# A change to a kernel

A Trainium2 kernel in raw Bass. Each change is traced through the code before it is run; then its result is given, and at the end why.

## The inputs

From the reference program:

~~~python
D_MODEL = 1024
BATCH = 1
SEQ = 512
DEPTH = 2
DEC_BATCH = 1
DEC_SEQ = 32
PAST_LEN = 256
CHUNK = 64
HEAD_DIM = 64
H_A = 8
H_B = 4
H_C = 16
D_A = H_A * HEAD_DIM
D_B = H_B * 2 * HEAD_DIM
D_C = H_C * HEAD_DIM
IN_AB = 3 * D_A + 3 * D_B
IN_C = 3 * D_C + H_C
A_LEFT_CHUNKS = 8
A_PAST = A_LEFT_CHUNKS * CHUNK
A_BAND = A_PAST + CHUNK
REL_CLIP = 128
D_FF = 2816
N_SUB = 3
MACARON_W = 0.5
Q_BLOCK = 128
EPS = 1e-6
NEG_INF = -1e30
FORGET_BIAS_INIT = 3.0
ATTN_SCALE = HEAD_DIM ** -0.5
kernel_name = 'hybrid_chunk_stream_encoder_step'
_drawn_inputs = setup_inputs
def setup_inputs(seed: int = 0) -> dict:
    key = jax.random.key(seed)
    ks = jax.random.split(key, 32)
    n_even = (DEPTH + 1) // 2
    n_odd = DEPTH // 2
    a_win = min(A_PAST, PAST_LEN)
    def nrm(k, shape, s):
        return jax.random.normal(k, shape, jnp.float32) * s
    return {
        'x_prompt': nrm(ks[0], (BATCH, SEQ, D_MODEL), 1.0),
        'x_sample': nrm(ks[1], (DEC_BATCH, DEC_SEQ, D_MODEL), 1.0),
        'c_prompt': nrm(ks[2], (BATCH, D_MODEL), 1.0),
        'c_sample': nrm(ks[3], (DEC_BATCH, D_MODEL), 1.0),
        'cache_a_k': nrm(ks[4], (n_even, DEC_BATCH, a_win, H_A, HEAD_DIM), 1.0),
        'cache_a_v': nrm(ks[5], (n_even, DEC_BATCH, a_win, H_A, HEAD_DIM), 1.0),
        'cache_b_k': nrm(ks[6], (n_even, DEC_BATCH, PAST_LEN, H_B, 2 * HEAD_DIM), 1.0),
        'cache_b_v': nrm(ks[7], (n_even, DEC_BATCH, PAST_LEN, H_B, 2 * HEAD_DIM), 1.0),
        'cache_c_k': nrm(ks[8], (n_odd, DEC_BATCH, PAST_LEN, H_C, HEAD_DIM), 1.0),
        'cache_c_v': nrm(ks[9], (n_odd, DEC_BATCH, PAST_LEN, H_C, HEAD_DIM), 1.0),
        'cache_c_logf': jax.nn.log_sigmoid(FORGET_BIAS_INIT + nrm(ks[10], (n_odd, DEC_BATCH, PAST_LEN, H_C), 1.0)),
        'w_ada': nrm(ks[11], (DEPTH, D_MODEL, 3 * N_SUB * D_MODEL), 0.1 * D_MODEL ** -0.5),
        'b_ada': nrm(ks[12], (DEPTH, 3 * N_SUB * D_MODEL), 0.02),
        'norm_pre': 1.0 + nrm(ks[13], (DEPTH, N_SUB, D_MODEL), 0.05),
        'norm_post': 1.0 + nrm(ks[14], (DEPTH, N_SUB, D_MODEL), 0.05),
        'ffn_w_gate': nrm(ks[15], (DEPTH, 2, D_MODEL, D_FF), D_MODEL ** -0.5),
        'ffn_w_up': nrm(ks[16], (DEPTH, 2, D_MODEL, D_FF), D_MODEL ** -0.5),
        'ffn_w_down': nrm(ks[17], (DEPTH, 2, D_FF, D_MODEL), D_FF ** -0.5),
        'w_in_ab': nrm(ks[18], (n_even, D_MODEL, IN_AB), D_MODEL ** -0.5),
        'w_out_ab': nrm(ks[19], (n_even, D_A + D_B, D_MODEL), (D_A + D_B) ** -0.5),
        'relpos_a': nrm(ks[20], (n_even, H_A, 2 * REL_CLIP + 1), 0.2),
        'lambda_b': nrm(ks[21], (n_even, 4, HEAD_DIM), 0.1),
        'subln_b': 1.0 + nrm(ks[22], (n_even, 2 * HEAD_DIM), 0.05),
        'w_in_c': nrm(ks[23], (n_odd, D_MODEL, IN_C), D_MODEL ** -0.5),
        'b_f': FORGET_BIAS_INIT + nrm(ks[24], (n_odd, H_C), 0.5),
        'w_out_c': nrm(ks[25], (n_odd, D_C, D_MODEL), D_C ** -0.5),
    }
def setup_inputs(seed=0):
    import zlib
    import numpy as np
    out = dict(_drawn_inputs(seed))
    spreads = {}
    factors = {'relpos_a': 2.927}
    for name, (base, spread) in spreads.items():
        noise = np.random.default_rng([zlib.crc32(name.encode()), seed]).standard_normal(out[name].shape)
        drawn = base * np.exp(spread * noise) if base else spread * noise
        out[name] = __import__('jax').numpy.asarray(drawn.astype(out[name].dtype))
    for name, factor in factors.items():
        out[name] = (out[name] * factor).astype(out[name].dtype)
    return out
~~~

## The kernel

This version passes the check below. Parts that the changes do not touch are left out, as marked.

~~~python
from contextlib import ExitStack
import numpy as np
import concourse.bass as bass
from concourse import mybir
F32 = mybir.dt.float32
F32R = mybir.dt.float32r
I32 = mybir.dt.int32
ALU = mybir.AluOpType
ACT = mybir.ActivationFunctionType
AX = mybir.AxisListType
P = 128
DM = 1024
KT = DM // P
SEQ, DEC, PAST = 512, 32, 256
TOK = SEQ + DEC
# ... lines 16 to 18 left out
FT = D_FF // P
DK = FT // 2
# ... lines 21 to 26 left out
PSLOTS = 4
# ... lines 28 to 30 left out
NRAW, NHL = 4, 2
KIND = ["ffn", "ab", "ffn", "ffn", "c", "ffn"]
JOB = 512
JOB_U = 4
JOBS = 2 * 9 * DM // JOB
# ... lines 36 to 44 stand in the diff
LIN_STEPS = 12
class Stream:
    def __init__(self):
        self.units = []
        self.used = [0] * NRAW
# ... lines 50 to 52 left out
    def add(self, name, n, split=True, ring=NRAW):
        self.first[name] = len(self.units)
        for k in range(n):
            slot = k % ring if ring != NRAW else (self.start + k) % NRAW
            prev = self.last[slot]
            self.used[slot] += 1
# ... lines 59 to 64 left out
def plan():
    s = Stream()
    s.add("ada_start", JOB_U * FIRST_JOBS, split=False)
    for j, kind in enumerate(KIND):
        if kind == "ffn":
            for seg, job in enumerate((True, False)):
                for t in range(GU_TRIPS[j][seg]):
                    for name in TRIP[job]:
                        s.add(f"gu{j}_{seg}_{t}_{name}", 1, split=not name.startswith("ada"))
            s.add(f"out{j}", 2 * KT)
        else:
            if kind == "c":
                s.add("forget", 1)
            s.add(f"qkv{j}", 3 * KT, ring=3)
            s.add(f"out{j}", KT)
        if j + 1 < NSUB:
            s.add(f"gap{j}", JOB_U * GAP_JOBS, split=False)
    return s
def unit_at(s, run, k, i=None, step=0, count=1):
    n = (s.first[run] if isinstance(run, str) else run) + k
    def prev_split(m):
        idx = s.units[m][2]
# ... lines 87 to 98 stand in the diff
    di = us[1][2] - us[0][2] if count > 1 and idx is not None else 0
# ... lines 100 to 109 stand in the diff
    return unit_at(s, first, 0, i, len(trip), GU_TRIPS[j][seg] - 1)
def program(nc, ins, outs):
    (x_prompt, x_sample, c_prompt, c_sample, ca_k, ca_v, cb_k, cb_v, cc_k, cc_v, cc_logf,
     w_ada, b_ada, norm_pre, norm_post, ffn_wg, ffn_wu, ffn_wd, w_in_ab, w_out_ab, relpos,
     lambda_b, subln_b, w_in_c, b_f, w_out_c) = ins
    (y_p, y_s, pa_k, pa_v, pb_k, pb_v, pc_k, pc_v, pc_lf, sa_k, sa_v, sb_k, sb_v, sc_k, sc_v, sc_lf) = outs
    ws = plan()
    def colblocks(w):
        return w.rearrange("(k p) (f n) -> f p k n", p=P, n=P)
    ada_d = [w_ada[l].rearrange("(u k p) (c n) -> c u p k n", p=P, n=JOB, k=2) for l in range(2)]
    mod_dram = nc.dram_tensor("mod_rows", (2, JOBS * JOB), F32, kind="Internal").ap()
# ... lines 121 to 142 left out
    with ExitStack() as ctx:
        def sem(name):
            return ctx.enter_context(nc.semaphore(name))
        cursor = [((nc.sbuf_base + 63) // 64) * 64]
        def sb_at(name, shape, dt, offset):
            return nc.alloc_sbuf_tensor_at(name, shape, dt, offset=offset)
        def size(shape):
            return int(np.prod(shape[1:])) * 4
        def sb(name, shape, dt=F32):
            t = sb_at(name, shape, dt, cursor[0])
            cursor[0] += (size(shape) + 31) // 32 * 32
            return t
        raw = sb("raw", [P, NRAW, DK, P])
        w_hi = sb("w_hi", [P, NHL, DK, P], F32R)
        w_lo = sb("w_lo", [P, NHL, DK, P], F32R)
        x = sb("x", [P, KT, TOK])
        h_at = cursor[0]
        h_hi = sb("h_hi", [P, KT, TOK], F32R)
        h_lo = sb("h_lo", [P, KT, TOK], F32R)
# ... lines 162 to 170 stand in the diff
        warm = sb("warm", [P, NSUB])
        silu_c = sb("silu_c", [P, KT, 2])
        mod_out = sb("mod_out", [2, JOB])
        mod_in = sb("mod_in", [48, P])
# ... lines 175 to 188 left out
        act_hi = sb("act_hi", [P, FT, TOK], F32R)
# ... lines 190 to 200 left out
        cursor[0] = union
# ... lines 202 to 220 left out
        cursor[0] = mixer_top
# ... lines 222 to 224 left out
        clf_nat = sb("clf_nat", [P, 2, 16])
        bf_col = sb("bf_col", [16, 1])
        logf = sb("logf", [16, TOK])
        decay = sb("decay", [16, SEQ + PAST + DEC])
# ... lines 229 to 233 left out
        ones16 = sb_at("ones16", [16, TOK], F32, mixer_top + 4 * 2176)
        lin = ctx.enter_context(nc.psum_tensor("lin", [P, 4, 512], F32))
        ps_s = ctx.enter_context(nc.psum_tensor("ps_s", [P, 2, 512], F32))
        ps_t = ctx.enter_context(nc.psum_tensor("ps_t", [P, 512], F32))
# ... lines 238 to 250 left out
        raw_in = [sem(f"raw_in{k}") for k in range(NRAW)]
        unit_done = sem("unit_done")
        hi_done = sem("hi_done")
        hi_half = sem("hi_half")
        lo_done = sem("lo_done")
# ... lines 256 to 264 left out
        prod_done = sem("prod_done")
        act_hi_done = sem("act_hi_done")
# ... lines 267 to 276 left out
        t_done = sem("t_done")
        t_done_p = sem("t_done_p")
        h_done_p = sem("h_done_p")
        h_done = sem("h_done")
# ... lines 281 to 286 stand in the diff
        mod_turned = sem("mod_turned")
        coef = sem("coef")
        kv_evac = sem("kv_evac")
        tr_ps = sem("tr_ps")
# ... lines 291 to 318 left out
        fl_done = sem("fl_done")
# ... lines 320 to 359 left out
        class Stage:
# ... lines 361 to 374 left out
            def ev(self):
                return off[self.kind]["ev"] + 3 * self.st + 6 * self.ii
# ... lines 377 to 381 left out
            def unit(self, k):
                run = "qkv1" if self.kind == "ab" else "qkv4"
                if self.i is None:
                    return unit_at(ws, run, 3 * self.st + k)
                return unit_at(ws, run, 3 * self.st + k, self.i, 6, self.trips)
        def stages(eng, kind, emit, after_first=None):
            emit(Stage(kind, 0))
            if after_first is not None:
# ... lines 390 to 393 left out
            emit(Stage(kind, 7))
            emit(Stage(kind, 8))
        def settle(eng):
            eng.sem_inc(settled, 1)
# ... lines 398 to 407 stand in the diff
            found = []
            for s in range(STEPS + 2):
                if st.new is not None and s in (5, 9, 12):
                    found.append((s, "turn"))
                j = s - lag
                if st.att is not None and 0 <= j < 10 and (st.att != "b" or j % 2):
                    found.append((s, "probs"))
            return found
        def ffn_index(j):
            return KIND[:j].count("ffn")
        def segments(eng, j, emit):
            for seg, n in enumerate(GU_TRIPS[j]):
                if n:
                    t0 = GU_TRIPS[j][0] * seg
                    loop(eng, n - 1, lambda i, seg=seg, t0=t0: emit(seg, i, t0, False))
                    emit(seg, n - 1, t0, True)
        def after_up(w_split, j, seg, i, a, last):
# ... lines 425 to 431 stand in the diff
                w_split(unit_at(ws, f"out{j}", 0), DK)
        def first_of(j):
            return first_gu(j) if KIND[j] == "ffn" else unit_at(ws, "forget" if KIND[j] == "c" else f"qkv{j}", 0)
        def first_gu(j):
            seg = 0 if GU_TRIPS[j][0] else 1
            return unit_at(ws, f"gu{j}_{seg}_0_gate0", 0)
        def next_down(j, i, a):
            return unit_at(ws, f"out{j}", 2 * a + 2, i, 4, KT // 2 - 1)
        def by_vector(n):
            return n > QT and (n - QT) % 2 == 0
        def copies_to(n):
            return sum(by_vector(q) == by_vector(n) for q in range(n + 1))
        def keys(t):
# ... lines 445 to 461 stand in the diff
            sp.dma_start(c_rows[8:16, :], c_sample.rearrange("g (k p) -> (g k) p", p=P)).then_inc(const_in, 16)
            for k, src in enumerate((norm_pre, norm_post)):
                sp.dma_start(norm_rows[48 * k:48 * k + 48, :],
                             src.rearrange("l s (k p) -> (l s k) p", p=P)).then_inc(const_in, 16)
            for l in range(2):
                sp.dma_start(ada_rows[:, l, :], b_ada[l].rearrange("(f p) -> f p", p=P)).then_inc(const_in, 16)
            sp.dma_start(x_nat[:, 0:QT, :], x_prompt[0].rearrange("(t q) n -> q t n", q=P)).then_inc(x_in, 16)
            sp.dma_start(x_nat[0:DEC, QT, :], x_sample[0]).then_inc(x_in, 16)
            for n in range(FIRST_JOBS):
                for k in range(JOB_U):
                    load_ada(unit_at(ws, "ada_start", JOB_U * n + k), 0, n, k)
            for j, kind in enumerate(KIND):
                if kind == "ffn":
                    for seg, n in enumerate(GU_TRIPS[j]):
# ... lines 476 to 509 left out
                if j + 1 < NSUB:
                    for k in range(JOB_U * GAP_JOBS):
                        if j == 0 and k == JOB_U:
                            sp.wait_ge(rel_dram, 32)
                            sp.wait_ge(mean_done, 2)
                            for hd in range(8):
                                src = bass.AP(rel_scratch.tensor, 384 * P * hd + P - 1, [[384 - 1, P], [1, 2 * P]])
                                sp.dma_start(rel_bias[:, hd, :], src).then_inc(rel_loaded, 16)
                        layer, job = divmod(GAP_JOB0[j] + k // JOB_U, JOBS // 2)
                        load_ada(unit_at(ws, f"gap{j}", k), layer, job, k % JOB_U)
            for n in range(2 * (QT + 1)):
                a, t = divmod(n, QT + 1)
                c = slice(a * SEQ, a * SEQ + DM // 2)
                sp.wait_ge(nat_v if by_vector(n) else nat_a, copies_to(n))
                if t < QT:
                    sp.dma_start(y_p[0, t * P:(t + 1) * P, c], x_nat[:, t, c]).then_inc(stored, 16)
                else:
                    sp.dma_start(y_s[0, :, c], x_nat[0:DEC, t, c]).then_inc(stored, 16)
            sp.wait_ge(stored, 32 * (QT + 1))
            for par in range(2):
                sp.wait_ge(kv_stored[par], 64 * 8)
            sp.wait_ge(lf_stored, 32)
        @block.gpsimd
        def _(pool):
            nc.gpsimd.memset(ident[:], 0.0).then_inc(pool_const, 1)
# ... lines 535 to 548 left out
            def store_job(job):
                pool.wait_ge(job_copied, job + 1)
                settle(pool)
                pool.dma_start(mod_dram[:, bass.ds(job * JOB, JOB)], mod_out[:, :]).then_inc(job_stored, 16)
# ... lines 553 to 561 left out
            def post_norm(j):
                pool.wait_ge(rstd_done, 2 * j + 2)
                pool.wait_ge(y_copied, 1 + 8 * (j + 1))
                for m in POOL_Y:
                    nc.gpsimd.tensor_tensor(y[:, m, :], y[:, m, :], rstd[:], ALU.mult).then_inc(y_norm_p, 1)
            def pre_norm(j):
                pool.wait_ge(rstd_done, 2 * j + 1)
                pool.wait_ge(coef, coef_ready[j])
                for m in sorted(POOL_X + POOL_H):
                    if m in POOL_X:
                        pool.wait_ge(h_lo_done, 8 * j + m - 3)
                        nc.gpsimd.tensor_tensor(slot4(m), x[:, m, :], rstd[:], ALU.mult).then_inc(t_done_p, 1)
# ... lines 574 to 629 left out
            pool.dma_start(clf_nat[:], cc_logf[0, 0].rearrange("(t q) h -> q t h", q=P)).then_inc(fl_in, 16)
            pool.dma_start(bf_col[:], b_f.rearrange("a h -> h a")).then_inc(fl_in, 16)
            pool.wait_ge(fl_done, FL_DECAY)
            pool.dma_start(dec_scratch[:, :], decay[:]).then_inc(fl_dram, 16)
# ... lines 634 to 642 left out
        def _(pe):
            def products(u, out, k, moving_hi, moving_lo, first, last):
                hl = u["hl"]
# ... lines 646 to 652 left out
            def unit(u, out, tiles, hi, lo, k0=0, first=True, last=True, gradual=None):
                pe.wait_ge(lo_done, u["idx"] + 1)
                for k in range(tiles):
                    if gradual is not None:
# ... lines 657 to 659 left out
                m.then_inc(unit_done, 1)
            def ada_unit(u, k, job, out=ps_t[0:2, :]):
                if k == 0 and job >= FIRST_JOBS:
                    pe.wait_ge(job_copied, job)
                pe.wait_ge(raw_in[u["slot"]], u["landed"])
                w = raw[:, u["slot"], 0:KT, :].rearrange("p (k a) n -> p k (a n)", k=2)
                for t in range(2):
# ... lines 667 to 672 stand in the diff
                    q = 2 * (JOB // P * n + b)
                    m = nc.tensor.transpose(ps_o[:, q:q + 2], mod_out[:, b * P:(b + 1) * P], ident[0:2, 0:2])
                m.then_inc(mod_turned if n == FIRST_JOBS - 1 else first_turned, 1)
            def turn_mod(j):
                pe.wait_ge(mod_loaded, 32 * (j + 1))
                n = 48 if j + 1 < NSUB else 16
                nc.tensor.transpose(ps_o[:, 0:n], mod_in[0:n, :], ident[0:n, 0:n]).then_inc(mod_turned, 1)
            def mean(src, first, last):
                for a in range(2):
                    m = nc.tensor.matmul(ps_s[:, a, 0:HALF], mean_w[:], src[:, a * HALF:(a + 1) * HALF],
# ... lines 683 to 704 left out
            nc.tensor.transpose(ps_s[:, 0, 16:112], norm_rows[:], ident[0:96, 0:96]).then_inc(const_tr, 1)
            nc.tensor.transpose(ps_s[:, 1, 0:72], ada_rows[:, 0, :], ident[0:72, 0:72])
            nc.tensor.transpose(ps_s[:, 1, 72:144], ada_rows[:, 1, :], ident[0:72, 0:72]).then_inc(const_tr, 1)
            pe.wait_ge(x_in, 32)
            for m in range(KT):
# ... lines 710 to 713 left out
                nc.tensor.transpose(lin[:, 2 * (m % 2) + 1, 0:DEC], x_nat[0:DEC, QT, m * P:(m + 1) * P],
                                    ident[0:DEC, 0:DEC]).then_inc(xt_ps, 1)
# ... lines 716 to 725 left out
            def stage(st):
# ... lines 727 to 730 left out
                def lin_chunk(s, half):
# ... lines 732 to 734 left out
                    if part == 0 and half == 0:
                        pe.wait_ge(lo_done, u["idx"] + 1)
                        if k == 2 or st.st > 0:
                            pe.wait_ge(kv_evac, evs + (0, -1, 1)[k])
                        elif k == 1 and st.kind == "c":
                            pe.wait_ge(fl_done, 1)
                    kt = 2 * part + half
                    if st.st == 0 and k == 0 and st.i is None and (st.kind == "ab"):
                        pe.wait_ge(h_lo_done, 8 + kt + 1)
                    m = products(u, out, kt, h_hi[:, kt, :], h_lo[:, kt, :], kt == 0, kt == KT - 1)
                    if kt == KT - 1:
# ... lines 746 to 755 stand in the diff
                    elif step == 9:
                        pe.wait_ge(kv_evac, evs + 2)
                        src = vT[:, :]
                    n = tr_plan(st).index((step, "turn"))
                    wait_tr(base + n)
                    if step in (5, 9):
                        for t in range(QT):
                            m = nc.tensor.transpose(ps_t[:, t * P:(t + 1) * P], src[:, t * P:(t + 1) * P], ident[:])
                    else:
                        pe.wait_ge(cache_k[new], 16 * (st.same_new + 1))
                        nc.tensor.transpose(ps_t[0:DEC, 0:P], kT[:, new, SEQ:TOK], ident[:])
                        nc.tensor.transpose(ps_t[0:DEC, P:2 * P], vT[:, SEQ:TOK], ident[:])
                        for c in range(2):
                            m = nc.tensor.transpose(ps_t[:, (2 + c) * P:(3 + c) * P], ck_nat[:, new, c, :], ident[:])
# ... lines 770 to 793 left out
                def transpose_probs(j, q):
                    t = order[j][0]
                    slot = (j - 1 if att == "b" else j) % PSLOTS
# ... lines 797 to 836 left out
                def turn_out(q):
# ... lines 838 to 841 left out
                    nc.tensor.transpose(ps_o[:, (2 + q % 2) * P:(2 + q % 2) * P + r], o_nat[0:r, q % 2, :],
                                        ident[0:r, 0:r]).then_inc(ot_ps, 1)
# ... lines 844 to 862 left out
            for j, kind in enumerate(KIND):
                if kind == "ffn":
                    def gu(seg, i, t0, j=j, first=False):
                        base = FT * ffn_index(j)
                        for name in TRIP[seg == 0]:
# ... lines 868 to 874 stand in the diff
                            pe.wait_ge(prod_done if up else gate_read, base + f)
                            unit(u, int(up), KT, h_hi, h_lo, gradual=8 * j if first and name == "gate0" else None)
                    n_job, n_plain = GU_TRIPS[j]
                    gu(0 if n_job else 1, 0, 0, first=True)
# ... lines 879 to 888 left out
                    def down(i, j=j):
                        for k in range(4):
                            m = 2 * i + k // 2
                            if k % 2 == 0:
                                pe.wait_ge(y_copied, 1 + 8 * j + m - 1)
                            unit(unit_at(ws, f"out{j}", k, i, 4, KT // 2), k // 2, DK, act_hi, act_lo,
                                 k0=DK * (k % 2), first=k % 2 == 0, last=k % 2 == 1)
                    loop(pe, KT // 2, down)
# ... lines 897 to 906 stand in the diff
                        for t in range(QT + 1):
                            m = nc.tensor.transpose(ps_s[0:rows(t), 0, 16 * t:16 * t + 16],
                                                    logf[:, t * P:t * P + rows(t)], ident[0:16, 0:16])
                        m.then_inc(fl_ps, 1)
                        for t in range(QT + 1):
                            t0 = t * P if t < QT else SEQ + PAST
                            m = nc.tensor.transpose(ps_s[0:rows(t), 1, 16 * t:16 * t + 16],
                                                    decay[:, t0:t0 + rows(t)], ident[0:16, 0:16])
# ... lines 915 to 917 left out
                    if kind == "ab":
                        for hd in range(4):
# ... lines 920 to 925 left out
                            nc.tensor.transpose(ps_s[:, 1, 0:DEC], b_nat[0:DEC, hd, QT, :],
                                                ident[0:DEC, 0:DEC]).then_inc(ot_ps, 1)
# ... lines 928 to 949 left out
        def _(act):
            def w_split(u, tiles):
                act.wait_ge(raw_in[u["slot"]], u["landed"])
                act.wait_ge(unit_done, u["hl_free"])
                nc.scalar.activation(w_hi[:, u["hl"], 0:tiles, :], raw[:, u["slot"], 0:tiles, :], ACT.Copy)\
                    .then_inc(hi_done, 1)
            def half_split(u, half, halves):
                if half == 0:
                    act.wait_ge(raw_in[u["slot"]], u["landed"])
                    act.wait_ge(unit_done, u["hl_free"])
# ... lines 960 to 962 left out
            def std(n):
# ... lines 964 to 966 left out
                nc.scalar.activation(two(rstd[:]), ps_s[:, :, 0:HALF], ACT.Sqrt, bias=eps[:, 0:1]).then_inc(std_done, 1)
# ... lines 968 to 978 left out
            def hidden(j):
                own = KT - len(POOL_H)
                act.wait_ge(coef, coef_ready[j])
                for m in range(KT):
# ... lines 983 to 995 left out
                    nc.scalar.activation(h_hi[:, m, :], h, ACT.Copy).then_inc(h_hi_done, 1)
            def square_out(j, m, a, u):
                act.wait_ge(unit_done, u["n"] + 1)
                act.wait_ge(sq_added, 8 * j + 1 + m - 1)
                nc.scalar.activation(two(work[:, a, :]), pair(a), ACT.Square).then_inc(sq_done, 1)
            def copy_job(u, job):
                act.wait_ge(unit_done, u["n"] + 1)
                if isinstance(job, int) and job < FIRST_JOBS:
                    act.wait_ge(first_turned, job)
                else:
                    act.wait_ge(job_stored, 16 * (job - FIRST_JOBS))
                    act.wait_ge(mod_turned, 1)
                src = start_bank(job) if isinstance(job, int) and job < FIRST_JOBS else ps_t[0:2, :]
                nc.scalar.activation(mod_out[:, :], src, ACT.Copy).then_inc(job_copied, 1)
# ... lines 1010 to 1012 left out
            nc.scalar.activation(silu_c[:].rearrange("p k g -> p g k"),
                                 ps_s[:, 0, 0:16].rearrange("p (g k) -> p g k", g=2), ACT.Silu).then_inc(silu_c_done, 1)
# ... lines 1015 to 1023 left out
            def stage(st):
# ... lines 1025 to 1027 left out
                def evac(k):
                    u = st.unit(k)
                    act.wait_ge(unit_done, u["n"] + 1)
# ... lines 1031 to 1033 left out
                def empty_turn(step):
                    n = plan_t.index((step, "turn"))
                    act.wait_ge(tr_ps, st.at("tr") + n + 1)
                    if step in (5, 9):
# ... lines 1038 to 1040 left out
                        nc.scalar.activation(dst, ps_t[:, :], ACT.Copy).then_inc(tr_out, 1)
                    else:
                        nc.scalar.activation(k_nat[0:DEC, st.new, QT, :], ps_t[0:DEC, 0:P], ACT.Copy)
                        nc.scalar.activation(v_nat[0:DEC, st.new, QT, :], ps_t[0:DEC, P:2 * P], ACT.Copy)
                        nc.scalar.activation(ckT[:, st.new, :], ps_t[:, 2 * P:4 * P], ACT.Copy).then_inc(tr_out, 1)
                def empty_probs(j, q, lag):
# ... lines 1047 to 1050 left out
                    if t < QT:
                        nc.scalar.activation(probsT[:, q % 2, 0:t + 1, :].rearrange("p b n -> p (b n)"),
                                             ps_t[:, 0:(t + 1) * P], ACT.Copy).then_inc(tr_out, 1)
# ... lines 1054 to 1065 left out
                def out_hi(q):
# ... lines 1067 to 1069 left out
                    nc.scalar.activation(o_hi[:, st.tile_of(-1), t * P:t * P + r],
                                         ps_o[:, (2 + q % 2) * P:(2 + q % 2) * P + r], ACT.Copy).then_inc(o_hi_done, 1)
# ... lines 1072 to 1100 left out
            for j, kind in enumerate(KIND):
                if kind == "ffn":
                    base = FT * ffn_index(j)
# ... lines 1104 to 1108 left out
                    def gu(seg, i, t0, last, j=j, base=base):
                        for a in range(2):
                            f = 2 * (i + t0) + a
                            w_split(gu_unit(ws, j, seg, f"up{a}", i), KT)
# ... lines 1113 to 1122 stand in the diff
                    def down(i, last=False, j=j):
                        for a in range(2):
                            w_split(unit_at(ws, f"out{j}", 2 * a + 1, i, 4, KT // 2 - 1), DK)
                            if not (last and a == 1):
                                w_split(next_down(j, i, a), DK)
                            square_out(j, 2 * i + a, a, unit_at(ws, f"out{j}", 2 * a + 1, i, 4, KT // 2 - 1))
                    with act.Fori(0, KT // 2 - 1) as i:
                        down(i)
                    warm_sqrt(j)
                    down(KT // 2 - 1, last=True)
# ... lines 1133 to 1138 stand in the diff
                        nc.scalar.activation(l_t[:], u_t[:], ACT.Ln).then_inc(fl_act, 1)
                    def empty_forget():
                        for n, (dst, k) in enumerate(((lf_nat, 0), (dqT, 1))):
                            act.wait_ge(fl_ps, 2 + n)
                            nc.scalar.activation(dst[:, 0:QT, :], ps_s[:, k, 0:64].rearrange("p (t h) -> p t h", h=16),
                                                 ACT.Copy).then_inc(fl_act, 1)
                            nc.scalar.activation(dst[0:DEC, QT, :], ps_s[0:DEC, k, 64:80], ACT.Copy).then_inc(fl_act, 1)
                    stages(act, kind, stage, empty_forget if kind == "c" else None)
                    if kind == "ab":
# ... lines 1148 to 1151 left out
                        for hd in range(4):
                            act.wait_ge(ot_ps, 20 + 2 * hd + 1)
                            nc.scalar.activation(o_hi[:, 4 + hd, 0:SEQ], ps_s[:, 0, :], ACT.Copy).then_inc(o_hi_done, 1)
# ... lines 1155 to 1177 left out
        def _(dve):
            def w_split(u, tiles):
                dve.wait_ge(hi_done, u["idx"] + 1)
                nc.vector.tensor_tensor(w_lo[:, u["hl"], 0:tiles, :], raw[:, u["slot"], 0:tiles, :],
                                        w_hi[:, u["hl"], 0:tiles, :].bitcast(F32), ALU.subtract).then_inc(lo_done, 1)
            def half_split(u, half, halves):
                dve.wait_ge(*((hi_done, u["idx"] + 1) if half else (hi_half, halves + 1)))
                t = slice(4 * half, 4 * half + 4)
                i = nc.vector.tensor_tensor(w_lo[:, u["hl"], t, :], raw[:, u["slot"], t, :],
                                            w_hi[:, u["hl"], t, :].bitcast(F32), ALU.subtract)
                if half:
                    i.then_inc(lo_done, 1)
            coef_n = [0]
            def step(ins):
# ... lines 1192 to 1197 stand in the diff
            def gain(a, j):
                return norms[:, a, j, :].rearrange("p (k o) -> p k o", o=1).broadcast_to([P, KT, 2])
            def coef_in(j):
                dve.wait_ge(mod_turned, j + 1)
                dve.wait_ge(h_hi_done, 8 * j)
                src = mod_ps[:, 8:24, :] if j > 0 else mod_ps0
                step(nc.vector.tensor_tensor(co_tmp[:], src, bias(j, 0, 16), ALU.add))
                step(nc.vector.tensor_copy(co_shift[:], co_tmp[:, 0:KT, :]))
                step(nc.vector.scalar_tensor_tensor(co_scale[:], co_tmp[:, KT:2 * KT, :], 1.0, gain(0, j), ALU.add, ALU.mult))
                assert coef_n[0] == coef_ready[j], (j, coef_n[0], coef_ready[j])
# ... lines 1208 to 1219 left out
            def pre_norm(j):
                if j > 0:
                    inverse(2 * j + 1)
                for m in range(KT + 1):
                    if m == 1 and j > 0:
                        w_split(first_of(j), KT)
                    if m < KT and m not in POOL_X:
                        if m >= 4:
                            dve.wait_ge(h_lo_done, 8 * j + m - 3)
                        nc.vector.tensor_tensor(slot4(m), x[:, m, :], rstd[:], ALU.mult).then_inc(t_done, 1)
# ... lines 1230 to 1233 left out
            def post_norm(j):
# ... lines 1235 to 1237 left out
                for m in range(KT + 1):
                    if m < KT and m not in POOL_Y:
                        nc.vector.tensor_tensor(y[:, m, :], y[:, m, :], rstd[:], ALU.mult).then_inc(y_norm, 1)
# ... lines 1241 to 1249 left out
            def take_out(j, m, a, last):
                dve.wait_ge(sq_done, sq_base[j] + m + 1)
                nc.vector.tensor_copy(two(y[:, m, :]), pair(a)).then_inc(y_copied, 1)
                if not last:
                    dve.wait_ge(sq_added, 8 * j + 1 + m)
                    nc.vector.tensor_tensor(sq_sum[:], sq_sum[:], work[:, a, :], ALU.add).then_inc(sq_added, 1)
            dve.wait_ge(silu_c_done, 1)
            nc.vector.tensor_copy(norms[:].rearrange("p a s k -> p (a s k)"), ps_s[:, 0, 16:112]).then_inc(vec_const, 1)
            dve.wait_ge(const_tr, 2)
            nc.vector.tensor_copy(ada_b[:].rearrange("p l f -> p (l f)"), ps_s[:, 1, 0:144]).then_inc(vec_const, 1)
            dve.wait_ge(vec_const, 2)
            for m in range(KT):
                dve.wait_ge(xt_ps, m + 1)
# ... lines 1263 to 1268 stand in the diff
            nc.vector.tensor_reduce(lam[:, 0:2], lam_p, AX.X, ALU.add).then_inc(lam_done, 1)
            inverse(1)
            dve.wait_ge(lam_done, 3)
            step(nc.vector.tensor_tensor(lam[:, 4:5], lam[:, 3:4], lam[:, 2:3], ALU.subtract))
            step(nc.vector.tensor_scalar(lam[:, 7:8], lam[:, 4:5], -LAM_INIT, None, ALU.add))
            step(nc.vector.tensor_scalar(sub_g[:], sub_g[:], 1.0 - LAM_INIT, None, ALU.mult))
# ... lines 1275 to 1279 left out
            w_split(first_of(0), KT)
            pre_norm(0)
            def stage(st):
# ... lines 1283 to 1326 left out
                def combine(q):
# ... lines 1328 to 1331 left out
                    nc.vector.tensor_scalar(probs[0:r, b, 0:n], probs[0:r, b, 0:n], row_inv[0:r, 2 * q + 1:2 * q + 2],
                                            lam[0:r, 7:8], ALU.mult, ALU.mult).then_inc(comb_half, 1)
                    dve.wait_ge(comb_half, st.at("comb") + q + 1)
                    nc.vector.scalar_tensor_tensor(probs[0:r, a, 0:n], probs[0:r, a, 0:n], row_inv[0:r, 2 * q:2 * q + 1],
                                                   probs[0:r, b, 0:n], ALU.mult, ALU.add).then_inc(comb_done, 1)
                def take(j, q):
# ... lines 1338 to 1348 left out
                    nc.vector.tensor_scalar(o_nat[0:r, nq % 2, HD * hh:HD * hh + HD],
                                            ps_o[0:r, (q % 2) * P:(q % 2) * P + HD], row_inv[0:r, j:j + 1],
                                            None, ALU.mult).then_inc(o_read, 1)
# ... lines 1352 to 1377 left out
            def forget_gate():
                count = [0]
                def fl(ins, wait=True):
                    count[0] += 1
                    ins.then_inc(fl_done, 1)
                    if wait:
                        dve.wait_ge(fl_done, count[0])
                dve.wait_ge(fl_in, 32)
                dve.wait_ge(unit_done, unit_at(ws, "forget", 0)["n"] + 1)
                fl(nc.vector.tensor_scalar(two(z_t[:]), pair(1)[0:16], bf_col[:, 0:1], None, ALU.add))
                fl(nc.vector.scalar_tensor_tensor(e_t[:], z_t[:], -1.0, z_t[:], ALU.mult, ALU.min))
                dve.wait_ge(fl_act, 1)
                fl(nc.vector.tensor_scalar(u_t[:], e_t[:], 1.0, None, ALU.add))
                fl(nc.vector.scalar_tensor_tensor(logf[:], u_t[:], -1.0, e_t[:], ALU.add, ALU.subtract))
                dve.wait_ge(fl_act, 2)
                fl(nc.vector.reciprocal(u_t[:], u_t[:]))
                fl(nc.vector.tensor_tensor(logf[:], logf[:], u_t[:], ALU.mult))
                fl(nc.vector.tensor_tensor(l_t[:], l_t[:], logf[:], ALU.subtract))
                fl(nc.vector.scalar_tensor_tensor(logf[:], z_t[:], 0.0, l_t[:], ALU.min, ALU.subtract))
                fl(nc.vector.memset(ones16[:], 1.0))
                fl(nc.vector.tensor_tensor_scan(decay[:, 0:SEQ], ones16[:, 0:SEQ], logf[:, 0:SEQ], 0.0,
                                                ALU.mult, ALU.add), False)
# ... lines 1400 to 1406 stand in the diff
                                           ALU.subtract))
                assert count[0] == FL_DECAY
            def coefs_after(j):
                if j + 1 < NSUB:
                    coef_in(j + 1)
                coef_gate(j)
            for j, kind in enumerate(KIND):
                if kind == "ffn":
                    base = FT * ffn_index(j)
                    def gu(seg, i, t0, last, j=j, base=base):
                        for a in range(2):
# ... lines 1418 to 1424 stand in the diff
                            nc.vector.tensor_tensor(two(prod[:, a, :]), two(work[:, a, :]), pair(1), ALU.mult)\
                                .then_inc(prod_done, 1)
                            dve.wait_ge(act_hi_done, base + f + 1)
                            dve.wait_ge(prod_done, base + f + 1)
                            nc.vector.tensor_tensor(act_lo[:, f, :], prod[:, a, :], act_hi[:, f, :].bitcast(F32),
                                                    ALU.subtract).then_inc(act_lo_done, 1)
                    segments(dve, j, gu)
                    if j == 0:
                        w_split(unit_at(ws, f"out{j}", 0), DK)
# ... lines 1434 to 1447 left out
                else:
                    if kind == "ab":
                        dve.wait_ge(rel_loaded, 16 * 8)
                        dve.wait_ge(pool_const, 11)
                        step(nc.vector.memset(rel_bias[0:HD, :, 2 * P - HD:2 * P], NEG))
                        step(nc.vector.tensor_copy(dist[:], dist_i[:]))
                        step(nc.vector.scalar_tensor_tensor(dist[:], dist[:], -1.0, dist[:], ALU.mult, ALU.max))
                        step(nc.vector.memset(dist[0:HD, SEQ - HD:SEQ], 1e35))
                        nc.vector.memset(b_sq[:], 1.0).then_inc(b_inv, 1)
# ... lines 1457 to 1462 stand in the diff
                        dve.wait_ge(b_std, 1)
                        nc.vector.reciprocal(b_sq[:].rearrange("p h t -> p (h t)"), b_sq[:].rearrange("p h t -> p (h t)"))\
                            .then_inc(b_inv, 1)
                        dve.wait_ge(b_inv, 2)
                        for hd in range(5):
                            if hd < 4:
                                for t in range(QT + 1):
                                    r = rows(t)
                                    i = nc.vector.scalar_tensor_tensor(b_nat[0:r, hd, t, :], b_nat[0:r, hd, t, :],
                                                                       b_sq[0:r, hd, t:t + 1], sub_g[0:r, :],
                                                                       ALU.mult, ALU.mult)
# ... lines 1474 to 1509 left out
def kernel(**inputs):
# ... lines 1511 to 1514 left out
    for name in _INS:
        a = np.ascontiguousarray(inputs[name])
        arrays[f"in_{name}"] = a
        ins.append(nc.dram_tensor(f"in_{name}", a.shape, mybir.dt.from_np(a.dtype), kind="ExternalInput").ap())
# ... lines 1519 to 1522 left out
~~~

## The check

Each version is built for the chip and then run in the instruction-level simulator with its race detector on. The run must end, and the outputs must be finite and agree with the reference within bounds. A version can fail by a data race, a semaphore race, a deadlock, NaN or inf, wrong values, a read of memory that it has not written, or a refusal by the build. The simulator fills memory that was never written with NaN and refuses most reads of bytes that still belong to an earlier tile.

## Change 1, to the kernel above

~~~diff
--- before.py
+++ after.py
@@ -36,9 +36,10 @@
 FIRST_JOBS = 2 * DM // JOB
 GU_TRIPS = {0: (10, 1), 2: (6, 5), 3: (6, 5), 5: (0, 11)}
 GU_JOB0 = {0: 4, 2: 18, 3: 26, 5: 36}
+ACC0 = {0: 0, 2: 10, 3: 16}
 GAP_JOBS = 2
 GAP_JOB0 = {0: 14, 1: 16, 2: 24, 3: 32, 4: 34}
-TRIP = {True: ["gate0", "ada0", "up0", "ada1", "gate1", "ada2", "ada3", "up1"],
+TRIP = {True: ["gate0", "ada0", "up0", "ada1", "gate1", "ada2", "up1", "ada3"],
         False: ["gate0", "up0", "gate1", "up1"]}
 FL_DECAY = 14
 STEPS = 14
@@ -87,12 +88,17 @@
         if idx is None or idx < NHL:
             return 0
         return 1 + next(q for q in range(m, -1, -1) if s.units[q][2] == idx - NHL)
+    def raw_free(m):
+        prev = s.units[m][3]
+        if prev is None:
+            return 0, 0
+        return (prev + 1, 0) if s.units[prev][2] is None else (0, s.units[prev][2] + 1)
     slot, use, idx, prev = s.units[n]
     if i is None or isinstance(i, int):
         n += step * (i or 0)
         slot, use, idx, prev = s.units[n]
         return dict(n=n, slot=slot, landed=16 * use, idx=idx, hl=None if idx is None else idx % NHL,
-                    raw_free=0 if prev is None else prev + 1, hl_free=prev_split(n))
+                    raw_free=raw_free(n), hl_free=prev_split(n))
     trips = [n + step * t for t in range(count)]
     us = [s.units[t] for t in trips]
     du = us[1][1] - us[0][1] if count > 1 else 0
@@ -100,10 +106,13 @@
     for t, u in enumerate(us):
         assert u[0] == slot and u[1] == use + du * t
         assert idx is None or (u[2] == idx + di * t and u[2] % NHL == idx % NHL)
-    raw = max((0 if u[3] is None else u[3] + 1) - step * t for t, u in enumerate(us))
+    raw = []
+    for v in zip(*(raw_free(m) for m in trips)):
+        slope = max(0, v[-1] - v[-2]) if count > 1 else 0
+        raw.append(max(0, max(w - slope * t for t, w in enumerate(v))) + slope * i if any(v) else 0)
     hlf = max(prev_split(m) - step * t for t, m in enumerate(trips))
     return dict(n=n + step * i, slot=slot, landed=16 * (use + du * i), idx=None if idx is None else idx + di * i,
-                hl=None if idx is None else idx % NHL, raw_free=max(raw, 0) + step * i, hl_free=max(hlf, 0) + step * i)
+                hl=None if idx is None else idx % NHL, raw_free=tuple(raw), hl_free=max(hlf, 0) + step * i)
 def gu_unit(s, j, seg, name, i, more=0):
     trip = TRIP[seg == 0]
     first = s.first[f"gu{j}_{seg}_0_{name}"] + more
@@ -162,9 +171,12 @@
         y = sb_at("y", [P, KT, TOK], F32, h_at)
         work = sb("work", [P, 2, TOK])
         prod = sb("prod", [P, 2, TOK])
+        acc_at = cursor[0]
         sq_sum = sb("sq_sum", [P, TOK])
         rstd = sb("rstd", [P, TOK])
+        acc = sb_at("acc", [P, 2, JOB], F32, acc_at)
         ident = sb("ident", [P, P])
+        pick = sb("pick", [P, 4])
         mean_w = sb("mean_w", [P, P])
         causal = sb("causal", [P, P])
         eps = sb("eps", [P, 1])
@@ -281,6 +293,7 @@
         h_hi_done = sem("h_hi_done")
         h_lo_done = sem("h_lo_done")
         first_turned = sem("first_turned")
+        acc_step = sem("acc_step")
         job_copied = sem("job_copied")
         job_stored = sem("job_stored")
         mod_loaded = sem("mod_loaded")
@@ -398,10 +411,12 @@
         def next_unit(st):
             return st.unit(3) if st.st < 7 else None
         def split_next(half_split, st, s):
+            if st.kind == "c" and st.i is None and st.st == 0 and s < 2:
+                return
             if st.new is not None and s >= 0 and s % 4 < 2 and s < 10:
                 u = st.unit(s // 4 + 1) if s < 8 else next_unit(st)
                 if u is not None:
-                    halves = st.ev() - (st.kind == "c") + s // 4
+                    halves = st.ev() - 2 * (st.kind == "c") + s // 4
                     half_split(u, s % 4, halves)
         def tr_plan(st):
             lag = 3 if st.att == "b" else 2
@@ -425,7 +440,7 @@
             if a == 0:
                 w_split(gu_unit(ws, j, seg, "gate1", i), KT)
             elif not last:
-                w_split(gu_unit(ws, j, seg, "up1", i, 1), KT)
+                w_split(gu_unit(ws, j, seg, "gate0", i, len(TRIP[seg == 0])), KT)
             elif seg == 0 and GU_TRIPS[j][1]:
                 w_split(unit_at(ws, f"gu{j}_1_0_gate0", 0), KT)
             elif j > 0:
@@ -445,17 +460,21 @@
             return (t + 1) * P if t < QT else PAST + DEC
         def rows(t):
             return P if t < QT else DEC
-        coef_ready = {0: 6}
+        coef_ready = {0: 8}
         for n in range(1, NSUB):
             coef_ready[n] = coef_ready[n - 1] + 3 + (0 if n == 1 else 3 if KIND[n - 2] == "ffn" else 2) \
                 + (4 if KIND[n - 1] == "ab" else 0)
         @block.sync
         def _(sp):
+            def slot_free(u):
+                for signal, value in zip((unit_done, lo_done), u["raw_free"]):
+                    if not isinstance(value, int) or value > 0:
+                        sp.wait_ge(signal, value)
             def load(u, src, tiles, cols=P):
-                sp.wait_ge(unit_done, u["raw_free"])
+                slot_free(u)
                 sp.dma_start(raw[:, u["slot"], 0:tiles, 0:cols], src).then_inc(raw_in[u["slot"]], 16)
             def load_ada(u, layer, job, k):
-                sp.wait_ge(unit_done, u["raw_free"])
+                slot_free(u)
                 sp.dma_start(raw[:, u["slot"], 0:KT, :].rearrange("p (k a) n -> p k (a n)", k=2),
                              ada_d[layer][job, k]).then_inc(raw_in[u["slot"]], 16)
             sp.dma_start(c_rows[0:8, :], c_prompt.rearrange("g (k p) -> (g k) p", p=P)).then_inc(const_in, 16)
@@ -667,6 +686,15 @@
                     kt = 2 * k + t
                     m = nc.tensor.matmul(out, silu_c[:, kt, :], w[:, t, :], start=kt == 0, stop=kt == KT - 1)
                 m.then_inc(unit_done, 1)
+            def acc_unit(u, k, job, nth):
+                pe.wait_ge(acc_step, 16 * nth + 4 * (k + 1))
+                if k < JOB_U - 1:
+                    pe.sem_inc(unit_done, 1)
+                    return
+                pe.wait_ge(job_copied, job)
+                for g in range(2):
+                    m = nc.tensor.matmul(ps_t[0:2, :], pick[:, 2 * g:2 * g + 2], acc[:, g, :], start=g == 0, stop=g == 1)
+                m.then_inc(unit_done, 1)
             def turn_first(n):
                 pe.wait_ge(job_copied, n + 1)
                 for b in range(JOB // P):
@@ -746,10 +774,8 @@
                         m.then_inc(unit_done, 1)
                 def turn(step):
                     new, base = st.new, st.at("tr")
-                    if st.st == 0 and st.kind == "ab" and step == 5:
-                        pe.wait_ge(job_copied, GAP_JOB0[0] + GAP_JOBS)
-                    if st.st == 0 and st.kind == "c" and step == 5:
-                        pe.wait_ge(fl_done, FL_DECAY - 2)
+                    if st.st == 0 and step == 5:
+                        pe.wait_ge(job_copied, GAP_JOB0[0 if st.kind == "ab" else 3] + GAP_JOBS)
                     if step == 5:
                         pe.wait_ge(kv_evac, evs + 1)
                         src = kT[:, new, :]
@@ -868,7 +894,7 @@
                             u = unit_at(ws, ws.first[f"gu{j}_{seg}_0_{name}"], 0, i, len(TRIP[seg == 0]),
                                         GU_TRIPS[j][seg])
                             if name.startswith("ada"):
-                                ada_unit(u, int(name[3]), GU_JOB0[j] + i)
+                                acc_unit(u, int(name[3]), GU_JOB0[j] + i, ACC0[j] + i)
                                 continue
                             f = 2 * (i + t0) + int(name[-1])
                             up = name.startswith("up")
@@ -897,10 +923,9 @@
                 else:
                     if kind == "c":
                         unit(unit_at(ws, "forget", 0), 1, KT, h_hi, h_lo, gradual=8 * j)
-                        pe.wait_ge(job_copied, GAP_JOB0[3] + GAP_JOBS)
                         pe.wait_ge(fl_in, 32)
                         for t in range(2):
-                            m = nc.tensor.transpose(ps_t[0:16, t * P:(t + 1) * P], clf_nat[:, t, :], ident[:])
+                            m = nc.tensor.transpose(ps_s[0:16, 0, t * P:(t + 1) * P], clf_nat[:, t, :], ident[:])
                         m.then_inc(fl_ps, 1)
                     def turn_forget():
                         pe.wait_ge(fl_done, FL_DECAY)
@@ -1113,10 +1138,10 @@
                             act.wait_ge(unit_done, gu_unit(ws, j, seg, f"gate{a}", i)["n"] + 1)
                             nc.scalar.activation(two(work[:, a, :]), pair(0), ACT.Silu).then_inc(gate_read, 1)
                             after_up(w_split, j, seg, i, a, last)
+                            act.wait_ge(prod_done, base + f + 1)
+                            nc.scalar.activation(act_hi[:, f, :], prod[:, a, :], ACT.Copy).then_inc(act_hi_done, 1)
                             if a == 1 and seg == 0:
                                 copy_job(gu_unit(ws, j, seg, "ada3", i), GU_JOB0[j] + i)
-                            act.wait_ge(prod_done, base + f + 1)
-                            nc.scalar.activation(act_hi[:, f, :], prod[:, a, :], ACT.Copy).then_inc(act_hi_done, 1)
                     segments(act, j, gu)
                     if j == 0:
                         w_split(unit_at(ws, "out0", 0), DK)
@@ -1133,6 +1158,7 @@
                 else:
                     if kind == "c":
                         w_split(unit_at(ws, "qkv4", 0), KT)
+                        w_split(unit_at(ws, "qkv4", 1), KT)
                         act.wait_ge(fl_done, 2)
                         nc.scalar.activation(e_t[:], e_t[:], ACT.Exp).then_inc(fl_act, 1)
                         act.wait_ge(fl_done, 3)
@@ -1192,6 +1218,18 @@
                 ins.then_inc(coef, 1)
                 coef_n[0] += 1
                 dve.wait_ge(coef, coef_n[0])
+            def accumulate(u, k, nth):
+                dve.wait_ge(raw_in[u["slot"]], u["landed"])
+                w = raw[:, u["slot"], 0:KT, :].rearrange("p (k a) n -> p k (a n)", k=2)
+                for r in range(4):
+                    kt, g = 2 * k + r // 2, r % 2
+                    if kt == 0:
+                        i = nc.vector.tensor_scalar(acc[:, g, :], w[:, 0, :], silu_c[:, 0, g:g + 1], None, ALU.mult)
+                    else:
+                        dve.wait_ge(acc_step, 16 * nth + 4 * k + r - 1)
+                        i = nc.vector.scalar_tensor_tensor(acc[:, g, :], w[:, r // 2, :], silu_c[:, kt, g:g + 1],
+                                                           acc[:, g, :], ALU.mult, ALU.add)
+                    i.then_inc(acc_step, 1)
             def bias(j, c, n):
                 f0 = (3 * (j % 3) + c) * KT
                 return ada_b[:, j // 3, f0:f0 + n].rearrange("p (k o) -> p k o", o=1).broadcast_to([P, n, 2])
@@ -1263,6 +1301,8 @@
                 nc.vector.tensor_copy(x[:, m, 0:SEQ], lin[:, 2 * (m % 2), :])
                 nc.vector.tensor_copy(x[:, m, SEQ:TOK], lin[:, 2 * (m % 2) + 1, 0:DEC]).then_inc(x_ready, 1)
             dve.wait_ge(lam_landed, 32)
+            step(nc.vector.memset(pick[:], 0.0))
+            step(nc.vector.memset(pick[:, 0:4:3], 1.0))
             lam_p = sq_sum[:, 0:2 * HD].rearrange("p (a d) -> p a d", a=2)
             nc.vector.tensor_tensor(lam_p, lam_in[:, 0:4:2, :], lam_in[:, 1:4:2, :], ALU.mult).then_inc(lam_done, 1)
             dve.wait_ge(lam_done, 1)
@@ -1400,7 +1440,7 @@
                 fl(nc.vector.tensor_tensor_scan(decay[:, SEQ + PAST:], ones16[:, 0:DEC], logf[:, SEQ:TOK], 0.0,
                                                 ALU.mult, ALU.add), False)
                 dve.wait_ge(fl_ps, 1)
-                fl(nc.vector.tensor_tensor_scan(decay[:, SEQ:SEQ + PAST], ones16[:, 0:PAST], ps_t[0:16, 0:PAST], 0.0,
+                fl(nc.vector.tensor_tensor_scan(decay[:, SEQ:SEQ + PAST], ones16[:, 0:PAST], ps_s[0:16, 0, 0:PAST], 0.0,
                                                 ALU.mult, ALU.add))
                 fl(nc.vector.tensor_copy(l_t[:, 0:1], decay[:, SEQ + PAST - 1:SEQ + PAST]))
                 fl(nc.vector.tensor_scalar(decay[:, SEQ:SEQ + PAST], decay[:, SEQ:SEQ + PAST], l_t[:, 0:1], None,
@@ -1418,7 +1458,13 @@
                             f = 2 * (i + t0) + a
                             u = gu_unit(ws, j, seg, f"up{a}", i)
                             w_split(u, KT)
+                            if seg == 0:
+                                if a == 0:
+                                    dve.wait_ge(unit_done, gu_unit(ws, j, seg, "gate0", i)["n"])
+                                accumulate(gu_unit(ws, j, seg, f"ada{2 * a}", i), 2 * a, ACC0[j] + i)
                             after_up(w_split, j, seg, i, a, last)
+                            if seg == 0:
+                                accumulate(gu_unit(ws, j, seg, f"ada{2 * a + 1}", i), 2 * a + 1, ACC0[j] + i)
                             dve.wait_ge(gate_read, base + f + 1)
                             dve.wait_ge(unit_done, u["n"] + 1)
                             dve.wait_ge(act_lo_done, base + f)
@@ -1457,6 +1503,7 @@
                         dve.wait_ge(b_inv, 1)
                     else:
                         w_split(unit_at(ws, "qkv4", 0), KT)
+                        w_split(unit_at(ws, "qkv4", 1), KT)
                         forget_gate()
                     stages(dve, kind, stage)
                     if kind == "ab":
~~~

### Trace

1. Hunks in order.
- Tables: `ACC0` is new; `TRIP[True]` now ends "up1", "ada3".
- `unit_at`: `raw_free` becomes a pair (unit_done, lo_done), with an affine bound for symbolic `i`.
- Allocation: `acc` [P,2,512] is laid over `sq_sum`/`rstd`; `pick` [P,4] is new; semaphore `acc_step` is new.
- `split_next`: c stage 0 skips s<2, and `halves` drops by 2.
- `after_up`: the next unit is named as gate0 plus one trip.
- `coef_ready[0]` becomes 8; SP gets `slot_free`.
- PE: `acc_unit` replaces `ada_unit` inside trips; the `turn` wait changes; clf transposes move from ps_t to ps_s bank 0.
- ACT: `copy_job` comes after act_hi; qkv4 unit 1 is split early.
- DVE: `accumulate`, the pick memsets, the scan source in ps_s, the trip calls, and the early qkv4 unit 1.

2. Does the alias of `acc` hit live data? `sq_sum` is 544*4 = 2176 bytes and `rstd` the same; `acc` is 4096, so it covers all of `sq_sum` and 1920 bytes of `rstd`. It covers nothing past `rstd`. In an FFN, `rstd` is read by `pre_norm(j)` on DVE and Pool. `hidden(j)` writes every `h_hi[:, m, :]`, and h_lo of each tile depends on that, so normalisation is behind DVE before the trips. `take_out` writes `sq_sum` only after `sq_done`, which follows an out unit later than the last acc matmul. The exact hidden waits are left out; the printed chain shows no live overlap.

3. Arithmetic of `accumulate`: kt = 2k + r//2 and g = r%2 reproduce ada_unit's kt = 2k + t. At k=0, r=2 the wait is 16*nth+1, which is r=0 finished; at k=3, r=3 it is 16*nth+14, which covers index 13, the previous write of the same g. `pick[:, 0:4:3]` sets columns 0 and 3, so the stationary pairs are [1,0] and [0,1] and the two matmuls fill rows 0 and 1 of ps_t. All fp32, SBUF operands, scalar [P,1]. Pick memsets sit in `step`, two more coef counts: 6+2 = 8.

4. Numbers of `ACC0`: trips 10, 6, 6 give starts 0, 10, 16. j=5 has no seg 0 trips, so its absent key is never used. First job target for k=3 is 16, last 16*21+16 = 352 = 22*16.

5. Overwrite of `acc` between jobs: DVE waits `unit_done >= gate0.n` before ada0, so the preceding trip's ada3 matmul has counted. `copy_job` waits ada3.n+1 and PE waits `job_copied >= job` before the next ps_t write. That protects ps_t.

6. Raw slots. A trip of eight on four slots puts, from an aligned start, gate0/gate1 in one slot, ada0/ada2 in the next, up0/up1, ada1/ada3. gate1's load waits lo_done of gate0: the DVE subtract is the last reader of raw, after ACT's copy. For gate0 at i=1 the previous user is gate1, idx e+2, so lo_done >= e+3; slope 4 extrapolated to i=0 gives e-1, already reached. A first-trip unit_done value followed by zeros has slope 0 and stays constant. Neither over-waits into a cycle.

7. Deadlock? One middle trip: DVE runs split up0, ada0, split gate1, ada1, prod, split up1, ada2, split next gate0, ada3, prod. ACT's split of next gate0 needs gate1 finished; PE runs gate1 before ada2. SP's load of ada3 needs ada1 counted, which PE does after acc_step from accumulate ada1. ACT's act_hi now precedes copy_job, so DVE's act_lo does not wait for ada3's copy. No cycle.

8. The c mixer. The early split of qkv4 unit 1 has hl_free = forget done; PE runs forget first. `halves`: with c's ev start 24, stage 0 unit 2 gives 24-2+1 = 23, matching the 23 half splits of ab, since c unit 1 no longer makes one. ps_s bank 0 is rewritten by `turn_forget` only after `fl_done >= FL_DECAY`, which follows the scan. ps_t in `turn` step 5 now waits job_copied for gap 3. These close.

9. Now `unit_done`. Before, every PE increment rode on a matmul. `acc_unit` for k<3 does `pe.wait_ge(acc_step, ...)` then `pe.sem_inc(unit_done, 1)`, a bare increment. Take a trip with gate0 = n0: gate0's last matmul counts n0 to n0+1 on completion; ada0's sem_inc comes next in program order. Does acc_step imply gate0 finished? accumulate ada0 waits raw_in and `unit_done >= gate0.n` = n0, that is everything before gate0, not gate0. The DVE split of up0 ahead of it waits hi_done, whose hl_free is two splits back, the previous trip's gate1. So four DVE ops can finish while gate0's product matmuls run.

10. Is the increment held by the queue? The Trainium skill's PSUM page says a semaphore increment on a sequencer instruction waits only for earlier instructions to be dispatched, and is not a completion signal; it belongs on the matmul. `sem_inc` carries no engine work. No drain stands between.

11. Consequence: ACT waits `unit_done >= gate0.n + 1` = n0+1 before Silu of pair(0). Value n0 plus ada0's bare increment is n0+1 with gate0 still writing lin. Two different increments can satisfy that wait. The same holds for ada1 after up0: accumulate ada1 follows the gate1 split, which requires gate0 only; DVE's wait up0.n+1 can be met by ada1's increment. ada2 after gate1 repeats it.

12. Raw reuse (ada0.n+1) survives either order, since ada0's own increment is needed there. The last ada3 matmul carries its own increment and is safe.

13. Weighing: aliasing, slots, and the c mixer close. The open fault is the bare increment on `unit_done` beside asynchronous matmul completions; first met in trip 0 of FFN 0. It should be reported as a wait that different increments can meet, ahead of the PSUM race on lin that would follow from it. The remaining doubt is whether the simulator's PE retires matmuls before a sequencer increment, in which case the version would pass.

Verdict before the run: it fails with a semaphore race (chance of passing: 36 in 100).

### Result

The version failed with a semaphore race.

~~~text
SemaphoreRace: PE (I-1736) increments semaphore 104:unit_done from 17 to 18 and is not ordered after Activation (I-9392)'s wait for it >= 17, which can be met by PE (I-1734) (incremented it to 17) and also by this update: on hardware the wait may pass after either.
~~~

## Why change 1 failed

Another version passed the same check. Against the failing version:

~~~diff
--- before.py
+++ after.py
@@ -689,6 +689,7 @@
             def acc_unit(u, k, job, nth):
                 pe.wait_ge(acc_step, 16 * nth + 4 * (k + 1))
                 if k < JOB_U - 1:
+                    pe.wait_ge(unit_done, u["n"])
                     pe.sem_inc(unit_done, 1)
                     return
                 pe.wait_ge(job_copied, job)
~~~

`FIRST_JOBS` is 2*1024/512 = 4, so `ada_start` fills units 0 to 15. The first trip's gate0 is unit 16 and ada0 is unit 17. The last gate0 matmul raises `unit_done` from 16 to 17; `acc_unit` for k<3 then issues a bare `pe.sem_inc(unit_done, 1)`, 17 to 18. ACT's wait for 17 is likely the Silu wait on gate0's `["n"] + 1`; the gate1 split also computes to 17, and the message does not say which.

Nothing orders that bare increment behind gate0's completion. The preceding `acc_step` wait only proves the DVE sums finished, and they wait only for 16. So on hardware the bare increment may arrive first and supply the 17.

The rule is the skill's PSUM page: semaphore ops are sequencer instructions, held only until earlier instructions are dispatched. Earlier, `ada_unit` put `m.then_inc(unit_done, 1)` on a matmul, and matmuls complete in program order.

The repair's `pe.wait_ge(unit_done, u["n"])` demands 17 before the increment, so 17 always means gate0 has landed. This is a cure. By that page a chip could be harmed too: Silu could read, or the gate1 split overwrite weights, under a running gate0 (not run).

The trace in hindsight. The forecast was right. Steps 9 to 11 decided it, with the reported mechanism.

Step 1: "`halves` drops by 2" is false; it subtracts 2 where it subtracted 1.

Step 6: "extrapolated to i=0 gives e-1" fails in FFN 0, where e=0: the bound clamps to 0, and a symbolic trip 1 gives 4, not 3. No cycle follows.

Step 9: "the previous trip's gate1" is false; up0 is idx e+1, so two back is e-1, the previous trip's up1. In trip 0 of FFN 0 no such split exists, and the bound for a symbolic `i` is 23-8 = 15, which the 16 `ada_start` counts already meet.

Step 8's "ev start 24" rests on left-out lines, as does part of step 2.

The message settles step 13's doubt: the checker does not take the bare increment as ordered. The feared PSUM race on lin is closed by the same wait in the passing version.

To carry over. When a counter's increment moves off a matmul onto a bare semaphore instruction, check, for each wait that does not count it, that it is ordered after that wait or after the increments that the wait counts; by the skill's PSUM page it is not held behind matmuls still in flight.
